# A change to a kernel

A Trainium2 kernel in raw Bass. Each change is traced through the code before it is run; then its result is given, and at the end why.

## The inputs

From the reference program:

~~~python
D_MODEL = 1024
BATCH = 1
SEQ = 1024
DEPTH = 1
PLE_DIM = 256
GDN_HEADS = 4
GDN_HEAD_DIM = 128
GDN_WIDTH = GDN_HEADS * GDN_HEAD_DIM
GDN_CONV = 4
GDN_CHUNK = 64
SB_HEADS = 8
SB_HEAD_DIM = 64
SB_WIDTH = SB_HEADS * SB_HEAD_DIM
SB_BLOCK = 128
D_MIX = GDN_WIDTH + SB_WIDTH
IN_COLS = 4 * GDN_WIDTH + 2 * GDN_HEADS + 3 * SB_WIDTH
N_GROUPS = 8
EXPERTS_PER_GROUP = 8
N_EXPERTS = N_GROUPS * EXPERTS_PER_GROUP
TOP_K = 2
D_EXPERT = D_MODEL // 4
MOE_BLOCK = 128
EPS = 1e-6
kernel_name = 'hybrid_gdn_stickbreak_hmoe_block'
_drawn_inputs = setup_inputs
def setup_inputs(seed: int = 0) -> dict:
    key = jax.random.key(seed)
    ks = jax.random.split(key, 22)
    f32 = jnp.float32
    def normal(k, shape, scale):
        return jax.random.normal(k, shape, f32) * scale
    def gain(k, shape):
        return 1.0 + 0.02 * jax.random.normal(k, shape, f32)
    return {
        'x': normal(ks[0], (BATCH, SEQ, D_MODEL), 1.0),
        'p': normal(ks[1], (DEPTH, BATCH, SEQ, PLE_DIM), 1.0),
        'ln_mix': gain(ks[2], (DEPTH, D_MODEL)),
        'w_in': normal(ks[3], (DEPTH, D_MODEL, IN_COLS), D_MODEL ** -0.5),
        'conv_w': normal(ks[4], (DEPTH, GDN_CONV, 3 * GDN_WIDTH), GDN_CONV ** -0.5),
        'a_log': jnp.log(jax.random.uniform(ks[5], (DEPTH, GDN_HEADS), f32, 1.0, 16.0)),
        'dt_bias': normal(ks[6], (DEPTH, GDN_HEADS), 0.1),
        'gdn_norm_w': gain(ks[7], (DEPTH, GDN_HEAD_DIM)),
        'sb_norm_w': gain(ks[8], (DEPTH, SB_HEAD_DIM)),
        'w_out': normal(ks[9], (DEPTH, D_MIX, D_MODEL), D_MIX ** -0.5),
        'ln_moe': gain(ks[10], (DEPTH, D_MODEL)),
        'w_router_group': normal(ks[11], (DEPTH, D_MODEL, N_GROUPS), D_MODEL ** -0.5),
        'b_router_group': normal(ks[12], (DEPTH, N_GROUPS), 0.01),
        'w_router_expert': normal(ks[13], (DEPTH, D_MODEL, N_EXPERTS), D_MODEL ** -0.5),
        'b_router_expert': normal(ks[14], (DEPTH, N_EXPERTS), 0.01),
        'w_expert_gate': normal(ks[15], (DEPTH, N_EXPERTS, D_MODEL, D_EXPERT), D_MODEL ** -0.5),
        'w_expert_up': normal(ks[16], (DEPTH, N_EXPERTS, D_MODEL, D_EXPERT), D_MODEL ** -0.5),
        'w_expert_down': normal(ks[17], (DEPTH, N_EXPERTS, D_EXPERT, D_MODEL), D_EXPERT ** -0.5),
        'ln_ple': gain(ks[18], (DEPTH, D_MODEL)),
        'w_ple_gate': normal(ks[19], (DEPTH, D_MODEL, D_MODEL), D_MODEL ** -0.5),
        'w_ple_proj': normal(ks[20], (DEPTH, PLE_DIM, D_MODEL), PLE_DIM ** -0.5),
        'ln_final': gain(ks[21], (D_MODEL,)),
    }
def setup_inputs(seed=0):
    import zlib
    import numpy as np
    out = dict(_drawn_inputs(seed))
    spreads = {}
    factors = {'a_log': 5.089,
     'dt_bias': 8.0,
     'gdn_norm_w': 5.471,
     'sb_norm_w': 3.176,
     'ln_moe': 3.077,
     'b_router_group': 6.598,
     'b_router_expert': 6.183,
     'ln_ple': 8.0,
     'ln_final': 2.748}
    for name, (base, spread) in spreads.items():
        noise = np.random.default_rng([zlib.crc32(name.encode()), seed]).standard_normal(out[name].shape)
        drawn = base * np.exp(spread * noise) if base else spread * noise
        out[name] = jnp.asarray(drawn.astype(out[name].dtype))
    for name, factor in factors.items():
        out[name] = (out[name] * factor).astype(out[name].dtype)
    return out
~~~

## The kernel

This version passes the check below. Parts that the changes do not touch are left out, as marked.

~~~python
import numpy as np
import concourse.bass as bass
from concourse import mybir
from contextlib import ExitStack
F32 = mybir.dt.float32
BF16 = mybir.dt.bfloat16
I32 = mybir.dt.int32
U32 = mybir.dt.uint32
ALU = mybir.AluOpType
ACT = mybir.ActivationFunctionType
AX = mybir.AxisListType
ds = bass.ds
P = 128
SEQ, D = 1024, 1024
NT = SEQ // P
KT = D // P
# ... lines 17 to 29 left out
NG, EPG, NE, DE, PLE = 8, 8, 64, 256, 256
# ... lines 31 to 44 left out
def stage_front(nc, A, S):
# ... lines 46 to 52 left out
    ident, v_sb, mx = S["ident"], S["v_sb"], S["mx"]
# ... lines 54 to 59 left out
    with ExitStack() as ctx:
        sb = lambda n, s, d=F32: ctx.enter_context(nc.sbuf_tensor(n, s, d))
        pb = lambda n, s, d=F32: ctx.enter_context(nc.psum_tensor(n, s, d))
        sems = []
        def sem(n):
            sems.append(nc.alloc_semaphore(n))
            return sems[-1]
# ... lines 67 to 95 left out
        z_sb = mx[:, 0:NT // 2, :].rearrange("p a (b n) -> p (a b) n", b=2)
        xn = [row_b[:, s].rearrange("p n m -> p (n m)")[:, 0:D] for s in range(2)]
# ... lines 98 to 129 left out
        with nc.Block() as block:
            @block.sync
            def _(sp):
# ... lines 133 to 143 left out
                for t in range(NT):
                    sp.dma_start(x_sb[:, t, :], x_tok[:, t, :]).then_inc(x_in[t], 16)
                    if t == 0:
                        sp.dma_start(ident[:], A["c_ident"]).then_inc(const_in, 16)
# ... lines 148 to 156 left out
                for ct in range(NCT):
# ... lines 158 to 160 left out
                    if ct == NQK:
# ... lines 162 to 164 left out
                        sp.dma_start(S["z_d"].rearrange("(t p) n -> p t n", p=P), z_sb).then_inc(z_stored, 16)
# ... lines 166 to 212 left out
            def _(pe):
                def transposes(t):
# ... lines 215 to 217 left out
                    for k in range(KT):
                        last = pe.transpose(pst[t % 2][:, k, :], xn[t % 2][:, k::KT], ident[:])
                    last.then_inc(tr_done, 1)
                def project(ct, half):
                    s = ct % 2
                    if half == 0:
# ... lines 224 to 226 left out
                    pe.wait_ge(hT_done, NT // 2 if ct == 0 and half == 0 else NT)
                    c = slice(half * 512, half * 512 + 512)
                    for k in range(KT):
                        last = pe.matmul(ps[s][:, c], w_ct[:, s, k, :], hT[:, k, c], start=k == 0, stop=k == KT - 1)
                    if half:
# ... lines 232 to 252 left out
                pe.transpose(ps_taps, taps_in[:], ident[0:CONV * NQKV, 0:CONV * NQKV]).then_inc(taps_tr, 1)
# ... lines 254 to 265 left out
                for t in range(NT):
                    for half in range(2):
                        token_rows(2 * t + half, t, half, half * ZH, ZH)
                    if t == 0:
                        square_sums(NQK - 1)
                for ct in range(NQK, NCT):
# ... lines 272 to 278 left out
                    if ct == NQK + 2:
                        pe.wait_ge(v_step, 16)
                        pe.wait_ge(a_step, 7)
                        pe.transpose(p_rows, cols[:].rearrange("p n i -> p (n i)"), ident[:]).then_inc(rows_tr, 1)
# ... lines 283 to 292 left out
            def _(act):
# ... lines 294 to 300 left out
                def conv_and_silu(ct):
# ... lines 302 to 305 left out
                    act.activation(u_sb[:, s, CONV - 1:], ps[s][:], ACT.Copy).then_inc(ch_copied, 1)
# ... lines 307 to 316 left out
                for t in range(NT):
                    act.wait_ge(tok_done, 2 * t + 1)
                    act.activation(z_sb[:, t, 0:ZH], psk[:, 0, 0:ZH], ACT.Silu).then_inc(tok_read, 1)
                    act.wait_ge(tok_done, 2 * t + 2)
                    act.activation(z_sb[:, t, ZH:GW], psk[:, 1, 0:GW - ZH], ACT.Silu)
                    act.activation(ba_sb[:, t, :], psk[:, 1, GW - ZH:ZH], ACT.Copy).then_inc(tok_read, 1)
# ... lines 323 to 341 left out
                def copy_channels(ct):
# ... lines 343 to 345 left out
                    act.activation(y_sb[:, s], ps[s][:], ACT.Copy).then_inc(ch_copied, 1)
# ... lines 347 to 353 left out
                for t in range(NT):
                    act.wait_ge(tok_done, 2 * NT + t + 1)
                    act.activation(v_sb[:, t, :], psk[:, t % 2, :], ACT.Copy).then_inc(tok_read, 1)
# ... lines 357 to 469 left out
            def _(pool):
                pool.memset(neghalf[:], -0.5).then_inc(nh_done, 1)
                pool.wait_ge(nh_done, 1)
                for t in range(NT):
                    pool.wait_ge(ss_done, t + 1)
                    pool.tensor_scalar(rsx[:, t:t + 1], ssx[:, t:t + 1], 1.0 / D, EPS, ALU.mult, ALU.add).then_inc(ms_done, 1)
# ... lines 476 to 488 left out
def stage_mixers(nc, A, S):
    ident, masks, dmask = S["ident"], S["masks"], S["dmask"]
    decay_qk, decay_kk = S["decay_qk"], S["decay_kk"]
    beta, col_kd, col_last, coef, col_q = S["beta"], S["col_kd"], S["col_last"], S["coef"], S["col_q"]
    w_o, nw, w_r, b_r, ln_row, z_sb = S["wide"], S["nw"], S["w_r"], S["b_r"], S["ln_row"], S["z_sb"]
# ... lines 494 to 499 left out
    with ExitStack() as ctx:
        sb = lambda n, s, d=F32: ctx.enter_context(nc.sbuf_tensor(n, s, d))
        pb = lambda n, s, d=F32: ctx.enter_context(nc.psum_tensor(n, s, d))
        sem = lambda n: ctx.enter_context(nc.semaphore(n))
# ... lines 504 to 544 left out
        with nc.Block() as block:
            @block.sync
            def _(sp):
# ... lines 548 to 550 left out
                def load_z(t, s):
                    sp.dma_start(z_sb[:, s], z_v[:, ds(t, 1), :].rearrange("p a n -> p (a n)")).then_inc(z_in[s], 16)
# ... lines 553 to 562 left out
                sp.dma_start(ln_row[:], A["ln_moe"][0:1, :].to_broadcast([P, D])).then_inc(small_in, 16)
# ... lines 564 to 573 left out
            def _(pe):
# ... lines 575 to 586 left out
                def transposes(i, k):
# ... lines 588 to 590 left out
                    for b in range((c1 - c0) // P):
                        last = pe.transpose(TB[k % 2][:, b * P:(b + 1) * P], wt[:, k % 3, b * P:(b + 1) * P], ident[:])
# ... lines 593 to 604 left out
                def delta(piece, j, s, i):
                    q, k, v = gst[:, s, 0:GH], gst[:, s, GH:2 * GH], gst[:, s, 2 * GH:3 * GH]
                    if piece == "xq":
                        pe.wait_ge(chunk_in[s], j * 16 + 16)
                        pe.wait_ge(O_ok, i + 1)
                        for h in range(GH):
                            last = pe.transpose(GC[:, h, :], X[:, h, :], ident[:])
# ... lines 612 to 615 left out
                    elif piece == "vt_kt":
                        for h in range(GH):
                            last = pe.transpose(GC[:, h, :], hd(v, h), ident[:])
                        last.then_inc(vt_done, 1)
                        for h in range(GH):
                            last = pe.transpose(GA[:, h, :], hd(k, h), ident[:])
                        last.then_inc(kt_done, 1)
                    elif piece[0] == "y":
# ... lines 624 to 634 left out
                        if n > 1:
                            for h in range(GH):
                                last = pe.transpose(GC[:, h, :], X[:, h, :], ident[:])
# ... lines 638 to 690 left out
            def _(act):
# ... lines 692 to 699 left out
                def evacuate(i, k):
# ... lines 701 to 704 left out
                    act.activation(wT[:, k % 2, 0:n], TB[k % 2][:, 0:n], ACT.Copy).then_inc(ev_done, 1)
                def delta(piece, i, first):
                    if piece[0] == "y":
                        n = int(piece[1])
                        act.wait_ge(y_done, i * LV + n)
                        act.activation(flat(Y), flat(GA), ACT.Copy).then_inc(Y_ok, 1)
                    if piece in ("xq", "y2"):
                        act.wait_ge(xt_done, i * LV + (2 if piece == "xq" else 3))
                        act.activation(flat(XT), flat(GC), ACT.Copy).then_inc(XT_ok, 1)
# ... lines 714 to 717 left out
                    elif piece == "vn":
                        act.wait_ge(vn_done, i + 1)
                        act.activation(flat(VN), flat(GC), ACT.Copy).then_inc(VN_ok, 1)
# ... lines 721 to 723 left out
                def body(j, s, i, first=False):
# ... lines 725 to 734 left out
                    act.activation(mx[:, :, ds(i * SD + GW, SD)], OB[:], ACT.Copy).then_inc(at_done, 1)
# ... lines 736 to 741 left out
            def _(dve):
# ... lines 743 to 760 left out
                def delta(piece, j, s, i, first, scale):
# ... lines 762 to 789 left out
                    elif piece == "y2" and not first:
# ... lines 791 to 797 left out
                        dve.tensor_tensor(o.rearrange("p a n -> p (a n)"), o.rearrange("p a n -> p (a n)"), z_sb[:, 1 - s], ALU.mult).then_inc(nm_ok, 1)
# ... lines 799 to 862 left out
                            pool.wait_ge(nss_ok, i + 1)
                            pool.sem_inc(passed, 1)
                            pool.tensor_scalar(nss[:], nss[:], 1.0 / GD, EPS, ALU.mult, ALU.add).then_inc(nms_ok, 1)
                            pool.wait_ge(nms_ok, i)
                            pool.tensor_tensor(nss[:], nss[:], nhalf[:], ALU.pow).then_inc(nrs_ok, 1)
                        weights(i, k)
                begin(0)
                body(0, 0, 0, first=True)
                body(0, 1, 1)
                with pool.Fori(0, NT // 2 - 2) as j:
                    body(j + 1, 0, 2 * j + 2)
                    body(j + 1, 1, 2 * j + 3)
                body(NT // 2 - 1, 0, NT - 2)
                body(NT // 2 - 1, 1, NT - 1, last=True)
# ... lines 877 to 883 stand in the diff
        for a, name in enumerate(("w_expert_gate", "w_expert_up")):
            w = A[name][0].rearrange("e (p k) f -> e p (k f)", k=KT)
            sp.dma_start(dst[:, e, a], w[ds(x * 2 + e, 1)].rearrange("a p n -> p (a n)")).then_inc(S["gu_in"][s], 16)
def load_down(sp, A, S, x, s):
    wdn = A["w_expert_down"][0].rearrange("e (p c) d -> e p (c d)", c=2)
    for e in range(2):
        sp.dma_start(S["w_d"][:, s, e].rearrange("p c d -> p (c d)"),
                     wdn[ds(x * 2 + e, 1)].rearrange("a p n -> p (a n)")).then_inc(S["dn_in"][s], 16)
def stage_output_projection(nc, A, S):
    ident, mx, lg_sb = (S[n] for n in ("ident", "mx", "lg_sb"))
    w_o, w_r, b_r, ln_row, z_sb = S["wide"], S["w_r"], S["b_r"], S["ln_row"], S["z_sb"]
    z_in, wo_ok, small_in = S["z_in"], S["wo_ok"], S["small_in"]
    NR = NG + NE
    HK = KT // 2
    x_v = A["x"][0].rearrange("(t p) d -> p t d", p=P)
    h_v = S["h_d"].rearrange("(t p) d -> p t d", p=P)
    with ExitStack() as ctx:
        sb = lambda n, s, d=F32: ctx.enter_context(nc.sbuf_tensor(n, s, d))
        pb = lambda n, s, d=F32: ctx.enter_context(nc.psum_tensor(n, s, d))
        sem = lambda n: ctx.enter_context(nc.semaphore(n))
        onehot, rank, npass, tab = S["onehot"], S["rank"], S["npass"], S["tab"]
        val, at_slot, slot_id, choice = S["val"], S["at_slot"], S["slot_id"], S["choice"]
# ... lines 906 to 912 stand in the diff
        hT = sb("hT4", [P, KT, P])
        p_m = pb("p_m", [P, KT, P])
        p_h = pb("p_h", [P, KT, P])
        p_x = pb("p_x", [P, 2, 512])
        p_r = pb("p_r", [P, NR])
        ps_rank = pb("ps_rank", [P, NT, NE])
        ps_cnt, p_tab = p_h[:, 0, 0:NE], p_m[:, HK, :]
        ps_of = lambda t: ps_rank[:, t, :] if t < NT - 1 else p_h[:, HK, 0:NE]
        i8, i64, steps = sb("i8", [P, NG]), sb("i64", [P, NE]), sb("r_steps", [P, SEQ // CAP])
        before, ones = sb("before", [P, P], BF16), sb("r_ones", [P, P], BF16)
        hot = sb("r_hot", [P, NT, NE], BF16)
        cand, ing, tmp8, big = sb("r_cand", [P, NG]), sb("r_ing", [P, NG]), sb("r_tmp8", [P, NG]), sb("r_big", [P, EPG, NG])
        gi, idx, eid = sb("r_gi", [P, 1]), sb("r_idx", [P, 2]), sb("r_eid", [P, 2])
        prod, below, cmax = sb("r_prod", [P, 2, NE]), sb("r_below", [P, SEQ // CAP]), sb("cmax", [P, 1])
        empty, tabf = sb("r_empty", [P, 2 * NE]), sb("r_tabf", [P, 2, NE])
# ... lines 928 to 938 stand in the diff
        msq_ok, ms_sum, ms_step, ms_ok, m_ok = (sem(n) for n in ("msq_ok", "ms_sum", "ms_step", "ms_ok", "m_ok"))
        gsq_ok, gs_sum, gs_step, gs_ok, gz_step, g_ok = (sem(n) for n in ("gsq_ok", "gs_sum", "gs_step", "gs_ok", "gz_step", "g_ok"))
        gtr_done, str_done, gT_ok, sT_ok, mm_done, x_ok, hs_ok, hp_step, hr_ok, h_ok = (sem(n) for n in (
            "gtr_done", "str_done", "gT_ok", "sT_ok", "mm_done", "x1_ok", "hs_ok", "hp_step", "hr_ok", "h_ok"))
        htr_done, hT_ok, r_done, lg_ok = (sem(n) for n in ("htr_done", "hT4_ok", "r_done", "lg_ok"))
        x_in = [sem("o_x_in0"), sem("o_x_in1")]
        h_out = [sem("h_out0"), sem("h_out1")]
        row = lambda t, c=slice(None): mx[:, t, c]
        heads = lambda t: mx[:, t, GW:].rearrange("p (h n) -> p h n", h=SH)
        with nc.Block() as block:
            @block.sync
            def _(sp):
                def load_rows(t, s):
                    sp.dma_start(x_sb[:, s], x_v[:, t, :]).then_inc(x_in[s], 16)
                load_rows(0, 0)
                load_rows(1, 1)
                for s in range(2):
                    load_gate_up(sp, A, S, s, s)
                sp.sem_inc(h_out[0], 16)
                sp.sem_inc(h_out[1], 16)
                def store_h(t, s):
                    sp.wait_ge(h_ok, t + 1)
                    sp.dma_start(h_v[:, t, :], h_sb[:, s]).then_inc(h_out[s], 16)
                for t in range(NT):
# ... lines 963 to 975 stand in the diff
                            sp.wait_ge(S["y_out"][s], 16)
                        for s in range(2):
                            load_down(sp, A, S, s, s)
                    store_h(t, t % 2)
                for s in range(2):
                    sp.wait_ge(h_out[s], 16 * (NT // 2 + 1))
            @block.gpsimd
            def _(pool):
                pool.memset(nh[:], -0.5).then_inc(const_ok, 1)
                pool.wait_ge(const_ok, 1)
                def heads_rms(t, s):
                    pool.wait_ge(ms_sum, t + 1)
                    pool.tensor_scalar(mss[:, s], mss[:, s], 1.0 / SD, EPS, ALU.mult, ALU.add).then_inc(ms_step, 1)
                    pool.wait_ge(ms_step, t + 1)
                    pool.tensor_tensor(mss[:, s], mss[:, s], nh[:], ALU.pow).then_inc(ms_ok, 1)
                def row_rms(t, s):
                    pool.wait_ge(hs_ok, t + 1)
                    pool.tensor_scalar(hss[:, s:s + 1], hss[:, s:s + 1], 1.0 / D, EPS, ALU.mult, ALU.add).then_inc(hp_step, 1)
# ... lines 994 to 1031 left out
                pool.tensor_copy(S["token_at"][:, 0:1], tab[:, 1, 0:1]).then_inc(S["token_ok"], 1)
                pool.wait_ge(S["token_ok"], 1)
                pool.indirect_dma_start(out=h_sb[:, 0, :], out_offset=None, in_=S["h_d"],
                                        in_offset=bass.IndirectOffsetOnAxis(ap=S["token_at"][:, 0:1].bitcast(U32), axis=0),
                                        bounds_check=SEQ - 1, oob_is_err=False).then_inc(S["xg_in"][0], 16)
            @block.scalar
            def _(act):
                def head_squares(t, s, nth):
                    if nth is not None:
                        act.wait_ge(ms_sum, nth)
                    act.activation(msq[:, s], row(t, slice(GW, None)), ACT.Square).then_inc(msq_ok, 1)
                def copy_g(t, s):
                    act.wait_ge(gtr_done, t + 1)
                    act.activation(mT[:, s, 0:HK].rearrange("p k n -> p (k n)"), p_m[:, 0:HK].rearrange("p k n -> p (k n)"), ACT.Copy).then_inc(gT_ok, 1)
                def copy_s(t, s):
                    act.wait_ge(str_done, t + 1)
                    act.activation(mT[:, s, HK:].rearrange("p k n -> p (k n)"), p_m[:, HK:].rearrange("p k n -> p (k n)"), ACT.Copy).then_inc(sT_ok, 1)
                def h_squares(t, s):
                    act.wait_ge(x_ok, t + 1)
                    if t:
                        act.wait_ge(hs_ok, t)
                    act.activation(hsq, row(t), ACT.Square, accum_out=hss[:, s:s + 1]).then_inc(hs_ok, 1)
                def h_copy(t):
                    act.wait_ge(htr_done, t + 1)
                    act.activation(hT[:].rearrange("p k n -> p (k n)"), p_h[:].rearrange("p k n -> p (k n)"), ACT.Copy).then_inc(hT_ok, 1)
                def step(t, s, half_t, first, last):
                    if not first:
                        if not last:
                            head_squares(t + 1, 1 - s, t)
                        h_copy(t - 1)
                    if not last:
                        copy_g(t + 1, 1 - s)
                        copy_s(t + 1, 1 - s)
                    h_squares(t, s)
                head_squares(0, 0, None)
                copy_g(0, 0)
                head_squares(1, 1, None)
                act.activation(hsq[:, 0:GW], row(NT - 1, slice(0, GW)), ACT.Square).then_inc(gsq_ok, 1)
                copy_s(0, 0)
# ... lines 1071 to 1086 stand in the diff
                    dve.wait_ge(msq_ok, t + 1)
                    dve.tensor_reduce(mss[:, s], msq[:, s].rearrange("p (h n) -> p h n", h=SH), AX.X, ALU.add).then_inc(ms_sum, 1)
                def norm_heads(t, s):
                    dve.wait_ge(ms_ok, t + 1)
                    dve.tensor_tensor(heads(t), heads(t), mss[:, s].unsqueeze(2).to_broadcast([P, SH, SD]), ALU.mult).then_inc(m_ok, 1)
                def add_to_x(t, s, n):
                    dve.wait_ge(mm_done, t + 1)
                    dve.wait_ge(x_in[s], n * 16 + 16)
                    dve.tensor_tensor(row(t), x_sb[:, s], p_x[:].rearrange("p a n -> p (a n)"), ALU.add).then_inc(x_ok, 1)
                def norm_h(t, s, nth):
                    dve.wait_ge(hr_ok, t + 1)
                    dve.wait_ge(h_out[s], 16 * nth + 16)
                    if t >= 2:
                        dve.wait_ge(htr_done, t - 1)
                    dve.scalar_tensor_tensor(h_sb[:, s], row(t), hss[:, s:s + 1], ln_row[:], ALU.mult, ALU.mult).then_inc(h_ok, 1)
# ... lines 1102 to 1104 left out
                def gated_last():
                    g = row(NT - 1, slice(0, GW))
                    dve.wait_ge(gsq_ok, 1)
                    dve.tensor_reduce(gss[:], hsq[:, 0:GW].rearrange("p (h n) -> p h n", h=GH), AX.X, ALU.add).then_inc(gs_sum, 1)
# ... lines 1109 to 1113 left out
                    dve.tensor_tensor(g, g, z_sb[:, 1], ALU.mult).then_inc(g_ok, 1)
# ... lines 1115 to 1200 left out
            def _(pe):
                def turn_g(t, first):
                    if not first:
                        pe.wait_ge(gT_ok, t)
                    for k in range(HK):
                        last = pe.transpose(p_m[:, k, :], row(t, slice(k * P, k * P + P)), ident[:])
                    last.then_inc(gtr_done, 1)
                def turn_s(t, first):
# ... lines 1209 to 1211 left out
                    for k in range(HK, KT):
                        last = pe.transpose(p_m[:, k, :], row(t, slice(k * P, k * P + P)), ident[:])
                    last.then_inc(str_done, 1)
                def project(s, k0, h):
                    for k in range(k0, k0 + HK):
                        last = pe.matmul(p_x[:, h, :], mT[:, s, k, :], w_o[:, k, h * 512:h * 512 + 512],
# ... lines 1218 to 1220 left out
                def h_transposes(t, s):
                    pe.wait_ge(h_ok, t + 1)
                    for k in range(KT):
                        last = pe.transpose(p_h[:, k, :], h_sb[:, s, k::KT], ident[:])
# ... lines 1225 to 1246 left out
                def step(t, s, half_t, first, last):
                    pe.wait_ge(gT_ok, t + 1)
                    if not first:
                        pe.wait_ge(x_ok, t)
# ... lines 1251 to 1256 left out
                    if not last:
                        if t == NT - 2:
                            pe.wait_ge(g_ok, 1)
                        turn_g(t + 1, False)
                        turn_s(t + 1, False)
                    pe.wait_ge(sT_ok, t + 1)
                    project(s, HK, 0)
                    if last:
                        earlier(t - 2)
                        within(t - 2)
                    project(s, HK, 1)
                    if not first:
                        route(t - 1)
                    if t >= 2 and not last:
                        if t == 2:
                            pe.wait_ge(rc_ok, 11)
                        earlier(t - 2)
                        within(t - 2)
                pe.wait_ge(wo_ok, 1)
                pe.wait_ge(small_in, 80)
# ... lines 1277 to 1309 stand in the diff
                    last = pe.matmul(ps_cnt, ones[:], hot[:, t, :], start=t == 0, stop=t == NT - 1)
# ... lines 1311 to 1317 stand in the diff
    w_g, lnp = S["w_g"], S["lnp"]
    NP, NPS, NL = NPAIR, NPAIR // 2, NPAIR // 2 - 1
    with ExitStack() as ctx:
        sb = lambda n, s, d=F32: ctx.enter_context(nc.sbuf_tensor(n, s, d))
# ... lines 1322 to 1328 stand in the diff
        xT = sb("xT", [P, 2, KT, P])
        sg = sb("sg", [P, DE])
        hs = sb("hs", [P, DE])
        hT = sb("hTe", [P, 2, P])
        ys = sb("ys", [P, 2, D])
        p_x = pb("pe_x", [P, KT, P])
        p_y = pb("pe_y", [P, D])
        p_gu = pb("pe_gu", [P, 2 * DE])
        p_h4 = pb("pe_h", [P, 4, P])
        p_h = p_h4[:, 0:2, :]
        p_h2 = pb("pe_h2", [P, 4, P])
        p_tab4 = pb("p_tab", [P, 512])
        p_tab = p_tab4[:, 0:2 * NE].rearrange("p (a e) -> p a e", a=2)
        PT = PLE // P
        free = w_gu[:, 1]
        w_p, p_all, p_in = S["w_p"], S["p_all"], S["p_in"]
        lnf, sq, gt = free[:, 4 * D:5 * D], free[:, 5 * D:6 * D], free[:, 6 * D:7 * D]
        pT = free[:, 7 * D:7 * D + 2 * PLE].rearrange("p (s k n) -> p s k n", s=2, k=PT)
        e_sb = w_d.rearrange("p s e c d -> p (s e c d)").rearrange("p (t d) -> p t d", t=NT)
# ... lines 1348 to 1358 left out
        pt_done, pT_ok, e_done, e_ok, wg_ok = (sem(n) for n in ("pt_done", "pT_ok", "e_done", "e_ok", "wg_ok"))
# ... lines 1360 to 1363 left out
        half = lambda x, h: x[:, h * 512:(h + 1) * 512]
# ... lines 1365 to 1382 left out
        with nc.Block() as block:
            @block.sync
            def _(sp):
# ... lines 1386 to 1405 left out
                sp.dma_start(lnf, A["ln_final"].unsqueeze(0).to_broadcast([P, D])).then_inc(lnf_in, 16)
# ... lines 1407 to 1421 left out
            def _(pool):
                def gather(col, s, n):
                    pool.sem_inc(passed, 1)
                    pool.tensor_copy(token_at[:, s:s + 1], tab[:, 1, ds(col, 1)]).then_inc(token_ok, 1)
                    pool.wait_ge(token_ok, n + 1)
                    pool.sem_inc(passed, 1)
                    pool.indirect_dma_start(out=xg[:, s, :], out_offset=None, in_=h_d,
                                            in_offset=bass.IndirectOffsetOnAxis(ap=token_at[:, s:s + 1].bitcast(U32), axis=0),
                                            bounds_check=SEQ - 1, oob_is_err=False).then_inc(xg_in[s], 16)
# ... lines 1431 to 1455 left out
                pool.tensor_copy(token_at[:, 1:2], tab[:, 1, 1:2]).then_inc(token_ok, 1)
                pool.wait_ge(token_ok, 2)
                pool.indirect_dma_start(out=xg[:, 1, :], out_offset=None, in_=h_d,
                                        in_offset=bass.IndirectOffsetOnAxis(ap=token_at[:, 1:2].bitcast(U32), axis=0),
                                        bounds_check=SEQ - 1, oob_is_err=False).then_inc(xg_in[1], 16)
# ... lines 1461 to 1463 left out
                def rms(t, n, summed, mid, done):
                    c = ss[:, t % 2, n:n + 1]
                    pool.wait_ge(summed, t + 1)
                    pool.tensor_scalar(c, c, 1.0 / D, EPS, ALU.mult, ALU.add).then_inc(mid, 1)
# ... lines 1468 to 1475 left out
            def _(pe):
                def tokens(s, n, nth):
                    pe.wait_ge(xg_in[s], nth * 16 + 16)
                    pe.wait_ge(xT_ok, n + 1)
                    pe.sem_inc(passed, 1)
                    for k in range(KT):
                        last = pe.transpose(p_x[:, k, :], xg[:, s, k::KT], ident[:])
# ... lines 1483 to 1493 left out
                def hidden(n):
                    pe.wait_ge(hs_ok, n + 2)
                    pe.wait_ge(hT_ok, n + 1)
                    for c in range(2):
                        last = pe.transpose(p_h[:, c, :], hs[:, c::2], ident[:])
# ... lines 1499 to 1521 left out
                    def last():
                        pe.wait_ge(hot_ok, b + 1)
                        for i in range(2 * NT):
                            k, t = divmod(i, NT)
                            last = pe.matmul(p_tab[:].rearrange("p a e -> p (a e)"), at_slot[:, k, t, :],
                                             val[:, k, :, t, :], start=i == 0, stop=i == 2 * NT - 1)
                        last.then_inc(tab_pe, 1)
                        gate_up(1, n0 + (NP - 1), b * NL + NPS)
                        down(0, n0 + (NP - 2), b * NL + NPS)
                        hidden(n0 + (NP - 1))
                        down(1, n0 + (NP - 1), b * NL + NPS)
                    pairs(pe, first, body, last)
                pe.sem_inc(xt_done, 1)
                pe.sem_inc(gu_done, 1)
                pe.sem_inc(ht_done, 1)
# ... lines 1537 to 1553 stand in the diff
                            last = pe.matmul(p_e[i % 4], pT[:, t % 2, k, :], half(w_p[:, k, :], h), start=k == 0, stop=k == PT - 1)
                        last.then_inc(e_done, 1)
                def turn_x(t):
                    pe.wait_ge(xn_ok, t + 1)
                    if t >= 1:
                        pe.wait_ge(fT_ok, t)
                    for k in range(KT):
                        last = pe.transpose(p_x[:, k, :], xn[:, t % 2, k::KT], ident[:])
                    last.then_inc(ft_done, 1)
# ... lines 1563 to 1578 stand in the diff
                turn_x(0)
                embed(NT - 1)
                pe.wait_ge(wg_ok, KT)
                for t in range(NT):
                    gate(t, 0)
                    if t + 1 < NT:
                        turn_x(t + 1)
                    gate(t, 1)
            @block.scalar
            def _(act):
                def one_pass(b):
                    with act.Fori(0, NPS) as j:
                        for r in range(2):
                            n = b * NP + j * 2 + r
                            act.wait_ge(gu_done, n + 2)
                            act.wait_ge(hs_ok, n + 1)
                            act.activation(sg[:], p_gu[:, 0:DE], ACT.Silu).then_inc(sg_ok, 1)
                            act.wait_ge(ht_done, n + 2)
                            act.wait_ge(y_done, n + 1)
                            act.activation(hT[:], p_h, ACT.Copy).then_inc(hT_ok, 1)
                act.sem_inc(hT_ok, 1)
                act.wait_ge(gate_v, 1)
                act.activation(ge[:], ge[:], ACT.Exp).then_inc(exp_ok, 1)
                act.wait_ge(gate_v, 2)
                act.activation(e2[:], e2[:], ACT.Exp).then_inc(exp_ok, 1)
# ... lines 1604 to 1612 stand in the diff
                def copy_x(t):
                    act.wait_ge(ft_done, t + 1)
                    act.activation(flat(fT[:, t % 2]), flat(p_x[:]), ACT.Copy).then_inc(fT_ok, 1)
                def sigmoid(t, h):
                    act.wait_ge(g_done, 2 * t + h + 1)
                    if t >= 1:
                        act.wait_ge(x3_ok, 2 * t - 1 + h)
                    act.activation(half(gt, h), half(p_y, h), ACT.Sigmoid).then_inc(gt_ok, 1)
                def first_squares(t):
                    act.wait_ge(x2_ok, t + 1)
                    if t >= 1:
                        act.wait_ge(s2_ok, t)
                    if t >= 2:
# ... lines 1626 to 1638 stand in the diff
                for t in range(NT):
                    if t + 1 < NT:
                        first_squares(t + 1)
                    sigmoid(t, 0)
                    if t + 1 < NT:
                        copy_x(t + 1)
                    sigmoid(t, 1)
                    act.wait_ge(x3_ok, 2 * t + 2)
                    act.wait_ge(s2_ok, min(t + 2, NT))
                    if t >= 2:
                        act.wait_ge(o_ok, t - 1)
                    squares(t, 1, s3_ok)
            @block.vector
            def _(dve):
                dve.sem_inc(xT_ok, 1)
# ... lines 1654 to 1667 left out
                def take(s, n):
                    dve.wait_ge(xt_done, n + 2)
                    dve.tensor_copy(xT[:, s], p_x[:]).then_inc(xT_ok, 1)
# ... lines 1671 to 1698 left out
                    take(0, n0)
                    def first():
                        combine(n0)
                        take(1, n0 + 1)
                        next_slots(b)
                    def body(q, s, j, r):
                        combine(n0 + q)
                        give(r, n0 + q - 1, b * NPS + j)
                        take(r, n0 + q + 1)
                    def last():
                        next_table(b)
                        combine(n0 + (NP - 1))
                        give(0, n0 + (NP - 2), b * NPS + NL)
                        give(1, n0 + (NP - 1), b * NPS + NL)
                    pairs(dve, first, body, last)
# ... lines 1714 to 1720 stand in the diff
                    dve.wait_ge(y_in[t % 2], 16 * (t // 2 + 1))
                    dve.scalar_tensor_tensor(x_sb[:, t, :], y_sb[:, t % 2, 0], gates[:, 0, t:t + 1], x_sb[:, t, :], ALU.mult, ALU.add).then_inc(x2_step, 1)
                    dve.wait_ge(x2_step, t + 1)
                    dve.scalar_tensor_tensor(x_sb[:, t, :], y_sb[:, t % 2, 1], gates[:, 1, t:t + 1], x_sb[:, t, :], ALU.mult, ALU.add).then_inc(x2_ok, 1)
                def norm(t):
                    dve.wait_ge(r2_ok, t + 1)
                    if t >= 2:
                        dve.wait_ge(ft_done, t - 1)
                    else:
                        dve.wait_ge(xg_in[t], n * (NPS * 16) + 16)
                    dve.tensor_scalar(xn[:, t % 2], x_sb[:, t, :], ss[:, t % 2, 0:1], None, ALU.mult).then_inc(xn_ok, 1)
# ... lines 1732 to 1740 stand in the diff
                def finish(t):
                    if t == 0:
                        dve.wait_ge(lnf_in, 16)
                    dve.wait_ge(r3_ok, t + 1)
# ... lines 1745 to 1751 stand in the diff
                norm(0)
                take_e(NT - 2)
                mix(1)
                take_e(NT - 1)
                norm(1)
                for t in range(NT):
                    add_e(t)
                    if t + 2 < NT:
                        mix(t + 2)
                        norm(t + 2)
                    finish(t)
def build_program(nc, A):
    dram = lambda n, s: nc.dram_tensor(n, s, F32, kind="Internal").ap()
    S = {"qkv_d": dram("qkv_d", [3 * GW, SEQ]), "sqk_d": dram("sqk_d", [2 * SW, SEQ]), "z_d": dram("z_d", [SEQ, GW]),
         "rows_d": dram("rows_d", [3 * TH, P]),
         "lb_d": dram("lb_d", [TH, NBLK, BS, BS]), "xb_d": dram("xb_d", [TH, NBLK, BS, BS]), "h_d": dram("h_d", [SEQ, D]), "y_d": dram("y_d", [2 * SEQ, D])}
    with ExitStack() as whole:
        def keep(stack, name, shape, dtype=F32):
            S[name] = stack.enter_context(nc.sbuf_tensor(name, shape, dtype))
        keep(whole, "ident", [P, P])
        keep(whole, "mx", [P, NT, D])
        late = whole.enter_context(ExitStack())
        for name, shape, stack in (("wide", [P, KT, D], whole), ("nw", [P, 2], late), ("w_r", [P, KT, NG + NE], late), ("b_r", [P, NG + NE], late),
                                   ("ln_row", [P, D], late), ("z_sb", [P, 2, GW], late)):
# ... lines 1776 to 1779 left out
        with ExitStack() as mixing:
            keep(mixing, "v_sb", [P, NT, SW])
            for name in ("decay_qk", "decay_kk"):
                keep(mixing, name, [P, TH, P])
            keep(mixing, "beta", [P, NT, GH])
            for name in ("col_kd", "col_last", "coef", "col_q"):
                keep(mixing, name, [P, TH])
            keep(mixing, "x_diag", [P, TH, BS])
            keep(mixing, "masks", [P, 2, P], I32)
            keep(mixing, "dmask", [P, P])
            keep(mixing, "gst", [P, 2, NQKV, P])
            keep(mixing, "qk_st", [P, 2, 2, SEQ])
# ... lines 1792 to 1797 left out
        keep(whole, "gates", [P, 2, NT])
        keep(whole, "w_gu", [P, 2, KT * D])
        S["w_g"] = S["w_gu"][:, 0].rearrange("p (k n) -> p k n", k=KT)
        S["w_d"] = S["wide"][:].rearrange("p (s e c) d -> p s e c d", s=2, e=2)
        S["gu_in"] = [whole.enter_context(nc.semaphore(f"gu_in{s}")) for s in range(2)]
        S["dn_in"] = [whole.enter_context(nc.semaphore(f"dn_in{s}")) for s in range(2)]
        S["y_out"] = [whole.enter_context(nc.semaphore(f"y_out{s}")) for s in range(2)]
        S["xg_in"] = [whole.enter_context(nc.semaphore(f"xg_in{s}")) for s in range(2)]
        for name in ("p_in", "tab_ok", "token_ok"):
            S[name] = whole.enter_context(nc.semaphore(name))
        keep(whole, "lnp", [P, KT])
        with ExitStack() as moe:
            keep(moe, "onehot", [P, 2, NT, NE])
            keep(moe, "rank", [P, 2, NT])
            keep(moe, "npass", [P, 1], I32)
            keep(moe, "lg_sb", [P, NT, NG + NE])
            for name in ("m_g", "m_1", "m_2"):
                keep(moe, name, [P, NT])
            keep(moe, "tab", [P, 2, 2 * NPAIR], I32)
# ... lines 1817 to 1823 stand in the diff
            S["at_slot"] = S["wide_tab"][:, 2 * D:].rearrange("p (k t n) -> p k t n", k=2, t=NT)
            keep(moe, "xg", [P, 2, D])
            keep(moe, "pw", [P, 4 * D])
            S["p_all"] = S["pw"][:, 0:2 * D].rearrange("p (t c) -> p t c", t=NT)
            S["w_p"] = S["pw"][:, 2 * D:].rearrange("p (k n) -> p k n", k=PLE // P)
            stage_output_projection(nc, A, S)
            late.close()
            stage_experts_and_embedding(nc, A, S)
def kernel(**inputs):
    import concourse.bacc as bacc
    from concourse.bass_utils import run_bass_kernel_spmd
    nc = bacc.Bacc("TRN2", target_bir_lowering=False, num_devices=1)
    arrays, A = {}, {}
    for name, a in {**inputs, **shape_constants()}.items():
        a = np.ascontiguousarray(a)
        arrays[f"in_{name}"] = a
        A[name] = nc.dram_tensor(f"in_{name}", a.shape, mybir.dt.from_np(a.dtype), kind="ExternalInput").ap()
    A["out"] = nc.dram_tensor("out_0", (1, SEQ, D), F32, kind="ExternalOutput").ap()
# ... lines 1842 to 1844 left out
~~~

## The check

Each version is built for the chip and then run in the instruction-level simulator with its race detector on. The run must end, and the outputs must be finite and agree with the reference within bounds. A version can fail by a data race, a semaphore race, a deadlock, NaN or inf, wrong values, a read of memory that it has not written, or a refusal by the build. The simulator fills memory that was never written with NaN and refuses most reads of bytes that still belong to an earlier tile.

## Change 1, to the kernel above

~~~diff
--- before.py
+++ after.py
@@ -877,7 +877,6 @@
 CAP = 64
 FAR = float(1 << 20)
 NPAIR = NE // 2
-EARLY = 2
 def load_gate_up(sp, A, S, x, s):
     dst = S["w_gu"][:, s].rearrange("p (e a n) -> p e a n", e=2, a=2)
     for e in range(2):
@@ -906,7 +905,7 @@
         h_sb, x_sb = S["xg"], S["p_all"].rearrange("p t c -> p (t c)").rearrange("p (s d) -> p s d", s=2)
         mT = S["w_p"].rearrange("p k n -> p (k n)").rearrange("p (s k n) -> p s k n", s=2, k=KT)
         nh = sb("o_nh", [P, SH])
-        msq, hsq = S["e_first"][:, 0].rearrange("p (s n) -> p s n", s=2), S["e_first"][:, 1]
+        msq, hsq = S["squares"][:, 0].rearrange("p (s n) -> p s n", s=2), S["squares"][:, 1]
         mss = sb("mss", [P, 2, SH])
         gss = sb("gss", [P, GH])
         hss = sb("hss", [P, 2])
@@ -928,11 +927,8 @@
         m_g, m_1, m_2 = S["m_g"], S["m_1"], S["m_2"]
         v, rc_ok, hot_ok, rank_done, rank_ok, slot_ok, cnt_done, tab_done = (sem(n) for n in (
             "rt_v", "rc_ok", "r_hot_ok", "rank_done", "rank_ok", "slot_ok", "cnt_done", "tab_done"))
-        ep_done, epT_ok, ee_done, ee_ok, pf_in, wp_in = (sem(n) for n in ("ep_done", "epT_ok", "ee_done", "ee_ok", "pf_in", "wp_in"))
         PT = PLE // P
-        p_all, w_p, e_first = S["p_all"], S["w_p"], S["e_first"]
-        pT = z_sb[:, 0].rearrange("p (t k n) -> p t k n", t=EARLY, k=PT)
-        p_first = z_sb[:, 1].rearrange("p (t c) -> p t c", t=EARLY)
+        p_all, w_p = S["p_all"], S["w_p"]
         half = lambda x, h: x[:, h * 512:(h + 1) * 512]
         far_ok = sem("far_ok")
         const_ok = sem("o_const")
@@ -963,13 +959,10 @@
                     if t + 2 < NT:
                         sp.wait_ge(x_ok, t + 1)
                         load_rows(t + 2, t % 2)
-                    if t == 2:
-                        sp.wait_ge(g_ok, 1)
-                        sp.dma_start(p_first, A["p"][0, 0, 0:EARLY * P].rearrange("(t p) c -> p t c", p=P)).then_inc(pf_in, 16)
                     if t == NT - 1:
                         for k in range(PT):
                             sp.wait_ge(mm_done, NT - 1 + k)
-                            sp.dma_start(w_p[:, k, :], A["w_ple_proj"][0].rearrange("(p k) c -> p k c", k=PT)[:, k, :]).then_inc(wp_in, 16)
+                            sp.dma_start(w_p[:, k, :], A["w_ple_proj"][0].rearrange("(p k) c -> p k c", k=PT)[:, k, :]).then_inc(S["p_in"], 16)
                         sp.wait_ge(x_ok, NT)
                         sp.dma_start(p_all, A["p"][0, 0].rearrange("(t p) c -> p t c", p=P)).then_inc(S["p_in"], 16)
                         for s in range(2):
@@ -1071,16 +1064,7 @@
                 act.wait_ge(gs_sum, 1)
                 for t in range(NT):
                     step(t, t % 2, t // 2, t == 0, t == NT - 1)
-                def copy_e(t, h):
-                    act.wait_ge(ee_done, 2 * t + h + 1)
-                    act.activation(half(e_first[:, t], h), p_x[:, h, :], ACT.Copy).then_inc(ee_ok, 1)
-                act.wait_ge(ep_done, 1)
-                act.activation(pT.rearrange("p t k n -> p (t k n)"), p_m[:, 0:EARLY * PT, :].rearrange("p k n -> p (k n)"), ACT.Copy).then_inc(epT_ok, 1)
-                copy_e(0, 0)
                 h_copy(NT - 1)
-                copy_e(0, 1)
-                copy_e(1, 0)
-                copy_e(1, 1)
             @block.vector
             def _(dve):
                 def sum_heads(t, s):
@@ -1277,33 +1261,13 @@
                 turn_g(0, True)
                 for t in range(NT):
                     step(t, t % 2, t // 2, t == 0, t == NT - 1)
-                def turn_p():
-                    for t in range(EARLY):
-                        for k in range(PT):
-                            last = pe.transpose(p_m[:, PT * t + k, :], p_first[:, t, k::PT], ident[:])
-                    last.then_inc(ep_done, 1)
-                def embed(t, h):
-                    pe.wait_ge(epT_ok, 1)
-                    if t == 0:
-                        pe.wait_ge(x_ok, NT)
-                    else:
-                        pe.wait_ge(ee_ok, 2 * t - 1 + h)
-                    for k in range(PT):
-                        last = pe.matmul(p_x[:, h, :], pT[:, t, k, :], half(w_p[:, k, :], h), start=k == 0, stop=k == PT - 1)
-                    last.then_inc(ee_done, 1)
-                pe.wait_ge(pf_in, 16)
-                turn_p()
                 for t in range(NT - 3):
                     table(t)
-                pe.wait_ge(wp_in, 32)
-                embed(0, 0)
                 h_transposes(NT - 1, 1)
                 table(NT - 3)
                 route(NT - 1)
                 earlier(NT - 2)
                 within(NT - 2)
-                embed(0, 1)
-                embed(1, 0)
                 earlier(NT - 1)
                 within(NT - 1)
                 for t in range(NT):
@@ -1311,7 +1275,6 @@
                 last.then_inc(cnt_done, 1)
                 table(NT - 2)
                 table(NT - 1)
-                embed(1, 1)
 def stage_experts_and_embedding(nc, A, S):
     onehot, rank, npass, ident = S["onehot"], S["rank"], S["npass"], S["ident"]
     h_d, y_d, w_gu, gu_in = S["h_d"], S["y_d"], S["w_gu"], S["gu_in"]
@@ -1322,7 +1285,7 @@
         pb = lambda n, s, d=F32: ctx.enter_context(nc.psum_tensor(n, s, d))
         sem = lambda n: ctx.enter_context(nc.semaphore(n))
         w_d, slot_id, val, at_slot, tab, xg, row_at = (S[n] for n in ("w_d", "slot_id", "val", "at_slot", "tab", "xg", "row_at"))
-        token_at, token_ok, xg_in, e_first = S["token_at"], S["token_ok"], S["xg_in"], S["e_first"]
+        token_at, token_ok, xg_in = S["token_at"], S["token_ok"], S["xg_in"]
         empty = sb("empty", [P, 2, NE])
         tabf = sb("tabf", [P, 2, NE])
         ge, gs, e2, den = sb("r_ge", [P, NT, NG]), sb("r_gs", [P, NT]), sb("r_e2", [P, NT]), sb("r_den", [P, NT])
@@ -1537,17 +1500,17 @@
                 pe.sem_inc(y_done, 1)
                 n = passes(pe, one_pass)
                 def turn_p(t):
-                    if t == EARLY:
-                        pe.wait_ge(p_in, 16)
-                    if t >= EARLY + 2:
-                        pe.wait_ge(pT_ok, t - EARLY - 1)
+                    if t == 0:
+                        pe.wait_ge(p_in, 48)
+                    if t >= 2:
+                        pe.wait_ge(pT_ok, t - 1)
                     for k in range(PT):
                         last = pe.transpose(p_t[t % 2][:, k, :], p_all[:, t, k::PT], ident[:])
                     last.then_inc(pt_done, 1)
                 def embed(t):
-                    pe.wait_ge(pT_ok, t - EARLY + 1)
+                    pe.wait_ge(pT_ok, t + 1)
                     for h in range(2):
-                        i = 2 * (t - EARLY) + h
+                        i = 2 * t + h
                         if i >= 4:
                             pe.wait_ge(e_ok, i - 3)
                         for k in range(PT):
@@ -1563,16 +1526,16 @@
                 def gate(t, h):
                     pe.wait_ge(fT_ok, t + 1)
                     if t == 0:
-                        pe.wait_ge(e_ok, 2 * (NT - EARLY) - 3 + h)
+                        pe.wait_ge(e_ok, 2 * NT - 3 + h)
                     else:
                         pe.wait_ge(gt_ok, 2 * t - 1 + h)
                     for k in range(KT):
                         last = pe.matmul(half(p_y, h), fT[:, t % 2, k, :], half(w_g[:, k, :], h), start=k == 0, stop=k == KT - 1)
                     last.then_inc(g_done, 1)
-                turn_p(EARLY)
-                turn_p(EARLY + 1)
+                turn_p(0)
+                turn_p(1)
                 pe.wait_ge(ys_ok, n * NP + 1)
-                for t in range(EARLY, NT - 1):
+                for t in range(NT - 1):
                     embed(t)
                     if t + 2 < NT:
                         turn_p(t + 2)
@@ -1604,9 +1567,9 @@
                 passes(act, one_pass)
                 flat = lambda x: x.rearrange("p k n -> p (k n)")
                 def copy_p(t):
-                    act.wait_ge(pt_done, t - EARLY + 1)
-                    if t >= EARLY + 2:
-                        act.wait_ge(e_done, 2 * (t - EARLY) - 2)
+                    act.wait_ge(pt_done, t + 1)
+                    if t >= 2:
+                        act.wait_ge(e_done, 2 * t - 2)
                     act.activation(flat(pT[:, t % 2]), flat(p_t[t % 2]), ACT.Copy).then_inc(pT_ok, 1)
                 def squares(t, n, summed):
                     act.activation(sq, x_sb[:, t, :], ACT.Square, accum_out=ss[:, t % 2, n:n + 1]).then_inc(summed, 1)
@@ -1626,13 +1589,13 @@
                         act.wait_ge(s3_ok, t - 1)
                         act.wait_ge(xn_ok, t - 1)
                     squares(t, 0, s2_ok)
-                copy_p(EARLY)
-                copy_p(EARLY + 1)
+                copy_p(0)
+                copy_p(1)
                 act.wait_ge(ple_in, 32)
                 for k in range(KT):
                     act.activation(w_g[:, k, :], w_g[:, k, :], ACT.Copy, scale=lnp[:, k:k + 1]).then_inc(wg_ok, 1)
-                    if k % 2 and k // 2 + EARLY + 2 < NT - 1:
-                        copy_p(k // 2 + EARLY + 2)
+                    if k % 2 and k // 2 + 2 < NT - 1:
+                        copy_p(k // 2 + 2)
                 first_squares(0)
                 copy_p(NT - 1)
                 copy_x(0)
@@ -1714,7 +1677,7 @@
                 n = passes(dve, one_pass)
                 def take_e(t):
                     for h in range(2):
-                        i = 2 * (t - EARLY) + h
+                        i = 2 * t + h
                         dve.wait_ge(e_done, i + 1)
                         dve.tensor_copy(half(e_sb[:, t, :], h), p_e[i % 4]).then_inc(e_ok, 1)
                 def mix(t):
@@ -1732,9 +1695,8 @@
                 def add_e(t):
                     for h in range(2):
                         dve.wait_ge(gt_ok, 2 * t + h + 1)
-                        e = e_first[:, t] if t < EARLY else e_sb[:, t, :]
-                        if t >= EARLY:
-                            dve.wait_ge(e_ok, 2 * (t - EARLY) + h + 1)
+                        e = e_sb[:, t, :]
+                        dve.wait_ge(e_ok, 2 * t + h + 1)
                         dve.tensor_tensor(half(gt, h), half(gt, h), half(e, h), ALU.mult).then_inc(ge_ok, 1)
                         dve.wait_ge(ge_ok, 2 * t + h + 1)
                         dve.tensor_tensor(half(x_sb[:, t, :], h), half(x_sb[:, t, :], h), half(gt, h), ALU.add).then_inc(x3_ok, 1)
@@ -1745,7 +1707,7 @@
                     if t >= 2:
                         dve.wait_ge(out_done[t % 2], 16 * (t // 2))
                     dve.scalar_tensor_tensor(o_sb[:, t % 2], x_sb[:, t, :], ss[:, t % 2, 1:2], lnf, ALU.mult, ALU.mult).then_inc(o_ok, 1)
-                for t in range(EARLY, NT - 3):
+                for t in range(NT - 3):
                     take_e(t)
                 mix(0)
                 take_e(NT - 3)
@@ -1817,7 +1779,7 @@
             keep(moe, "slot_id", [P, P])
             keep(moe, "row_at", [P, 2], I32)
             keep(moe, "token_at", [P, 2], I32)
-            keep(moe, "e_first", [P, EARLY, D])
+            keep(moe, "squares", [P, 2, D])
             keep(moe, "choice", [P, 2, NT, 2])
             keep(moe, "wide_tab", [P, 4 * D])
             S["val"] = S["wide_tab"][:, 0:2 * D].rearrange("p (k a t e) -> p k a t e", k=2, a=2, t=NT)
~~~

### Trace

**Step 1. Hunks in order.**
- 877: `EARLY` is deleted.
- 906: `msq`, `hsq` move from `S["e_first"]` to `S["squares"]`.
- 928: `ep_done, epT_ok, ee_done, ee_ok, pf_in, wp_in` go, with the local views `pT`, `p_first`.
- 963: the `p_first` load goes; two `w_p` loads now raise `S["p_in"]`.
- 1071: the ACT `copy_e` calls and the `pT` copy go; `h_copy(NT - 1)` stays.
- 1277, 1311: PE `turn_p` and `embed` go from the projection stage.
- 1322: `e_first` is no longer unpacked.
- 1537, 1563: PE `turn_p`, `embed`, `gate` are re-based from tile 2 to tile 0; the loop is `range(NT - 1)`.
- 1604, 1626: ACT `copy_p` is re-based, with its calls.
- 1714, 1732, 1745: DVE `take_e`, `add_e` and the `take_e` loop are re-based.
- 1817: `e_first [P, EARLY, D]` becomes `squares [P, 2, D]`, the same size.

**Step 2. `squares`.** It is kept in the `moe` stack before `stage_output_projection(nc, A, S)` is called. `msq` is half 0 and `hsq` half 1, exactly the bytes used before. `head_squares` and `h_squares` write them before the DVE reduces them, so the rename has its writer. With `copy_e` gone, nothing else in the printed stage writes there.

**Step 3. `p_in` count.** The SP loop issues, at `t == NT - 1`, two `w_p` loads (k = 0, 1) and one `p_all` load, each `.then_inc(S["p_in"], 16)`. The total is 48, and the wait is `pe.wait_ge(p_in, 48)` at `t == 0`. Could a partial set of increments satisfy it? Three times 16 equals the whole total, so 48 means that all three landed, which is the full-count rule the Trainium skill gives in "DMA: Bandwidth & Descriptors". The first read of `p_all` is in `turn_p(0)` and of `w_p` in `embed(0)`, both later on the PE than this wait.

**Step 4. Overwriting `mT`.** `w_p` shares bytes with `mT`: `w_p[:, k, :]` is `mT` slot k. The loads wait for `mm_done` at 7 and 8. Slot 0's last tile is 6 and slot 1's last is 7, if `mm_done` rises once per tile, as `add_to_x` waits for it. The `mm_done` waits and the `mT` view are unaltered by the change.

**Step 5. Removed PE work and its waits in the projection stage.** The removed waits are `pf_in`, `wp_in`, `epT_ok`, `x_ok` and `ee_ok`. Does `table(0)` now start while `p_m` is still being read? `p_tab` is `p_m[:, HK, :]`, in the second bank. The last reader there is `copy_s(7, 1)`, raising `sT_ok` to 8, and `step(7, ...)` on the PE has `pe.wait_ge(sT_ok, t + 1)` before its `project(s, HK, 0)`. This closes the bank. `p_x` has no writer left after tile 7. `p_h` is used as before: `h_transposes(7, 1)` waits for `h_ok`, and ACT still runs `h_copy(NT - 1)`. The bodies of `route`, `table` and `earlier` are left out.

**Step 6. New `e_sb` tiles.** `e_sb[:, 0]` and `e_sb[:, 1]` are new writes, into `w_d` slot 0, expert 0. Could a down-projection matmul still read them? The DVE writes only after `dve.wait_ge(e_done, i + 1)`. The PE raises `e_done` in `embed`, after all down-projection matmuls in its own order; the Trainium skill's "TensorE: Matmul & The Clock Gate" states that matmuls start and complete in program order. So the reads are over. `e_sb` has `NT` tiles, so indices 0 to 7 fit.

**Step 7. PSUM rotation.** `i = 2 * t + h` now runs 0 to 15 over `p_e[i % 4]`. `embed` at i >= 4 waits for `e_ok` i - 3, which means that use i - 4 was copied out. `gate(0, h)` waits for `e_ok` 13 + h, covering i = 12 and 13, residues 0 and 1. Formerly it waited for 9 + h, covering i = 8 and 9, also residues 0 and 1. The parity of `t % 2` is kept, since the shift is two.

**Step 8. `pT` handshake, formulas.** `turn_p(t)` for t >= 2 waits for `pT_ok` t - 1, which needs `copy_p(t - 2)`. `copy_p(t)` waits for `pt_done` t + 1 and, for t >= 2, `e_done` 2t - 2, the end of `embed(t - 2)`. `embed(t)` waits for `pT_ok` t + 1. These counts agree provided that `copy_p` is called once for each t from 0 to 7.

**Step 9. Is `copy_p` called eight times?** The calls are `copy_p(0)`, `copy_p(1)`, then inside `for k in range(KT)`:
`if k % 2 and k // 2 + 2 < NT - 1: copy_p(k // 2 + 2)`, then `copy_p(NT - 1)`.
- k = 1: `copy_p(2)`.
- k = 3: `copy_p(3)`.
- k = 5: `copy_p(4)`.
- k = 7: `copy_p(5)`.
- After the loop: `copy_p(7)`.

`copy_p(6)` is never called. Before the change the loop gave tiles 4, 5 and 6 (k = 7 gave 7, refused by `< NT - 1`), so 2 to 7 were complete: six copies, and `embed(7)` waited for 6. Now there are seven copies and `embed(7)` waits for 8. Could a left-out line call it? The hunk ends at line 1638 with `copy_x(0)`, and the printed text continues with ACT's final `for t in range(NT):`, which has no `copy_p`. Lines 1604 to 1638 are all printed.

**Step 10. Following it through.** After `copy_p(5)`, `pT_ok` is 6. On the PE, `embed(5)` needs 6 and runs, making `e_done` 12. `turn_p(7)` needs `pT_ok` 6 and runs, making `pt_done` 8. `embed(6)` needs 7 and stops.

ACT does `first_squares(0)`, waiting for `x2_ok` 1. DVE reaches `mix(0)` after `take_e(4)`, which needs `e_done` 10, so this clears. ACT then runs `copy_p(7)`: `pt_done` 8 and `e_done` 12 are both met. It writes `pT[:, 1]` and makes `pT_ok` 7.

That releases `embed(6)`, which reads `pT[:, 0]`, still tile 4's transpose. Its values would be wrong, but its read is ordered after `copy_p(4)`, and the bytes are written, so it is neither a race nor an unwritten read. `e_done` becomes 14.

**Step 11. The stop.** The PE runs `turn_x(0)` once `norm(0)` has raised `xn_ok`, then `embed(7)` waits for `pT_ok` 8, and no instruction is left to raise it past 7. ACT runs `copy_x(0)` and `first_squares(1)`, then `sigmoid(0, 0)` waits for `g_done` 1, raised only by `gate`, behind `embed(7)`. DVE stops in `take_e(7)` waiting for `e_done` 15. Could a hidden extra `pT_ok` increment supply the eighth? The old version's counts, six copies against a wait for 6, needed none, and every printed increment is in `copy_p`.

**Step 12. Remaining places.** `add_e` waits for `e_ok` 2t + h + 1 on the DVE's own copies, whose order matches. Space does not grow.

**Step 13. Weighing.** The missing `copy_p(6)` gives two consequences: stale data in `embed(6)`, and a wait that no increment can meet in `embed(7)`. The second is certain on every schedule, and it prevents any output comparison from being reached. The other hunks close. The forecast is a hang in the final stage, with PE, ACT and DVE all waiting.

Verdict before the run: it deadlocks (chance of passing: 2 in 100).

### Result

The version deadlocked.

~~~text
DeadlockException: Deadlock detected!
simulate(): machine quiescent with 22 timeline(s) still parked — deadlock:
  core 0 I-5369: parked on SemWait { wait: SyncWait { sync_type: semaphore, id: 228, ant_name: Some("o_ok"), wait_mode: sem_ge_imm, wait_value: Some(1), wait_reg: None }, receive_overhead_ns: 0 }
  core 0 I-5661: parked on SemWait { wait: SyncWait { sync_type: semaphore, id: 225, ant_name: Some("s3_ok"), wait_mode: sem_ge_imm, wait_value: Some(1), wait_reg: None }, receive_overhead_ns: 35 }
  core 0 I-6095: parked on SemWait { wait: SyncWait { sync_type: semaphore, id: 209, ant_name: Some("pT_ok"), wait_mode: sem_ge_imm, wait_value: Some(8), wait_reg: None }, receive_overhead_ns: 12 }
[cut]
~~~

## Trying a fix

Step 9 found it: `copy_p(6)` is never called. The message's `pT_ok` wait for 8 is `embed(7)` on the PE, as in steps 10 and 11. The parked waits for `o_ok` 1 and `s3_ok` 1 lie downstream of it. The message is cut after three.

~~~diff
--- before.py
+++ after.py
@@ -1597,4 +1597,5 @@
                     if k % 2 and k // 2 + 2 < NT - 1:
                         copy_p(k // 2 + 2)
+                copy_p(NT - 2)
                 first_squares(0)
                 copy_p(NT - 1)
~~~

The eight copies now run in tile order, so `pT_ok` reaches 8 and `embed(6)` reads its own tile. The new call waits for `pt_done` 7 and `e_done` 10; `embed(4)` and `turn_p(6)` supply them, needing only `take_e` up to tile 2, before `mix(0)`. The remaining risk is a left-out view over `e_sb` tiles 0 and 1, or PSUM placement, which the hang could have hidden. That risk looks small. Chance of passing: 90 in 100.

The patched version passed the check.

The run confirms that the build, the race detector and the values now pass; the patched version was not run on a chip. The patch cures the fault: tile 6 gets its own copy and no wait is weakened. It gives up only running that copy among the scalings of `w_g`. Calling `copy_p(2)` and `copy_p(3)` before the loop and `copy_p(k // 2 + 4)` inside it, with the condition moved likewise, would keep that, but was not run. The forecast's worry about left-out views did not come true.

## Why change 1 failed

The deciding rule is from the code: a wait for a count needs that many increments, and each `copy_p` gives one. In the first kernel `k // 2 + EARLY + 2` reached tiles 4, 5 and 6, so with tiles 2, 3 and 7 the six copies met a wait for 6. A chip would hang too, since no engine has another `pT_ok` increment; not run.

The trace in hindsight. Step 9 decided it by listing the calls, and steps 10 and 11 carried it through to the stop; these hold. Step 2 has a slip that does not touch the verdict: the squares in `hsq` that the DVE reduces are written by `act.activation(hsq[:, 0:GW], row(NT - 1, slice(0, GW)), ACT.Square)`, a writer it overlooks, while `h_squares` writes `hsq` only after `act.wait_ge(gs_sum, 1)`, that is, after that reduction.

The result settles step 11's doubt about a hidden eighth increment: there is none. Step 5 left the bodies of `route`, `table` and `earlier` unseen, and step 4 took `mm_done` as rising once per tile from an unprinted line; the patched version passes with both unchanged.

The other consequence named, stale tile 4 data in `embed(6)`, comes from the same missing call. The patched version does not have it, because `copy_p(NT - 2)` precedes `copy_p(NT - 1)`.

To carry over. When a change lengthens a sequence of tiles whose copies are spread over another loop's trips, list every call on the producing engine and compare the total with the highest value that the consumer waits for.
